# A change to a kernel

A Trainium2 kernel in Tile. Each change is traced through the code before it is run; then its result is given, and at the end why.

## The inputs

From the reference program:

~~~python
D_MODEL = 1024
BATCH = 1
SEQ = 512
DEPTH = 1
PLE_DIM = 256
ROPE_THETA = 500000.0
EPS = 1e-6
NEG_INF = -1e30
MIX_WIDTH = D_MODEL
MLA_V_DIM = 64
MLA_NOPE_DIM = 64
MLA_ROPE_DIM = 32
MLA_QK_DIM = MLA_NOPE_DIM + MLA_ROPE_DIM
MLA_WIDTH = MIX_WIDTH // 2
MLA_HEADS = MLA_WIDTH // MLA_V_DIM
MLA_Q_RANK = 3 * D_MODEL // 8
MLA_KV_RANK = 4 * MLA_V_DIM
Q_BLOCK = 128
DIL_HEAD_DIM = 64
DIL_WIDTH = MIX_WIDTH - MLA_WIDTH
DIL_HEADS = DIL_WIDTH // DIL_HEAD_DIM
DIL_ROT_DIM = DIL_HEAD_DIM // 4
DIL_PATTERNS = ((128, 1), (512, 4), (2048, 16))
IN_SPLITS = (MLA_Q_RANK, MLA_KV_RANK, MLA_ROPE_DIM, DIL_WIDTH, DIL_WIDTH, DIL_WIDTH)
IN_WIDTH = sum(IN_SPLITS)
PEER_KEYS = 128
PEER_EXPERTS = PEER_KEYS * PEER_KEYS
PEER_HEADS = 8
PEER_QDIM = 128
PEER_HALF = PEER_QDIM // 2
PEER_TOPK = 16
PEER_CHUNK = 128
kernel_name = "hybrid_mla_dilswa_peer_encoder"
_first_inputs = setup_inputs
_narrow_inputs = setup_inputs
~~~

The reference program's inputs, by name, type and shape:

~~~text
x: float32 [1, 512, 1024]
p: float32 [1, 1, 512, 256]
g_mix: float32 [1, 1024]
w_in: float32 [1, 1024, 2208]
g_cq: float32 [1, 384]
w_uq: float32 [1, 384, 768]
g_ckv: float32 [1, 256]
w_ukv: float32 [1, 256, 1024]
g_out_mla: float32 [1, 512]
g_out_dil: float32 [1, 512]
w_out: float32 [1, 1024, 1024]
g_ffn: float32 [1, 1024]
w_peer_q: float32 [1, 1024, 1024]
peer_keys1: float32 [1, 128, 64]
peer_keys2: float32 [1, 128, 64]
peer_u: float32 [1, 16384, 1024]
peer_v: float32 [1, 16384, 1024]
g_ple: float32 [1, 1024]
w_ple_gate: float32 [1, 1024, 1024]
w_ple_proj: float32 [1, 256, 1024]
g_final: float32 [1024]
~~~

## The kernel

This version passes the check below. Parts that the changes do not touch are left out, as marked.

~~~python
import math
from contextlib import ExitStack
import numpy as np
import concourse.bass as bass
import concourse.tile as tile
from concourse import mybir
from concourse.masks import make_identity
from concourse._compat import with_exitstack
F32 = mybir.dt.float32
I32 = mybir.dt.int32
U32 = mybir.dt.uint32
BF = mybir.dt.bfloat16
FR = mybir.dt.float32r
AF = mybir.ActivationFunctionType
OP = mybir.AluOpType
AX = mybir.AxisListType
P = 128
T = 512
D = 1024
NT = T // P
NC = D // P
EPS = 1e-6
CQ, CKV, KR = 384, 256, 32
NH = 8
HD = 64
QK = 96
MLA_SCALE = QK ** -0.5
DIL_SCALE = HD ** -0.5
K = 16
NK = 128
HK = NH * K
NEG = -3.0e38
G_MIX, G_CQ, G_CKV, G_OUT, G_PLE, G_FFN = 0, 8, 11, 13, 21, 29
G_COLS = 37
GATHER = 0
DENSE = [1, 2, 3]
ORDER = [1, 2, 3, 0]
LATE = DENSE.index(ORDER[2])
TD = len(DENSE) * P
CH = 32
GI = 4
ROWS = 8
SCB = 2
UB = 3
VB = 3
KE = 16
END = 10
JS = 1
FILL_A, FILL_B, FILL_D = 1.2, 3.0, 2.0
FILL_E = 3.2
PRE = ("gates", ORDER[2], 0)
WD = 0, 0, 0, 0
ED = 0, 0, 0, 0
HB, AB, GY, GP = 4,3,1.3,1
ENDAUTO = 1
MAN = 16
@with_exitstack
def encoder_kernel(ctx, tc, x, xT, pT, w_in, w_uq, w_ukv, w_out, w_pq, keysT, u, v, uT, vB, w_gate, w_proj,
                   gcols, g_ffn, g_final, bias, rope_m, rope_d, out):
    nc = tc.nc
    tok = [slice(t * P, (t + 1) * P) for t in range(NT)]
    perm = ctx.enter_context(tc.tile_pool(name="perm", bufs=1))
    att_s = ExitStack()
    att = att_s.enter_context(tc.tile_pool(name="att", bufs=1, side="right"))
    wk_s = ExitStack()
    wk = wk_s.enter_context(tc.tile_pool(name="wk", bufs=2))
    pj_s = ExitStack()
    pj = pj_s.enter_context(tc.tile_pool(name="pj", bufs=3))
    ps1_s = ExitStack()
    ps1 = ps1_s.enter_context(tc.tile_pool(name="ps1", bufs=2, space=bass.MemoryType.PSUM))
    def t4(shape, name):
        return wk.tile(shape, F32, tag="t4", name=name, bufs=3)
    def t2(shape, name):
        return wk.tile(shape, F32, tag="t2", name=name, bufs=6)
    gc = perm.tile([P, G_COLS], F32, name="gc")
    nc.sync.dma_start(gc, gcols)
    nTh = pj.tile([P, NC, T], FR, name="nTh", bufs=1)
    nTl = pj.tile([P, NC, T], FR, name="nTl", bufs=1)
    WCOLS = {"kv": (CQ, CQ + CKV + KR), "kd": (1184, 1696), "cq": (0, CQ), "qd": (672, 1184), "vd": (1696, 2208)}
    raw = {}
    def load_piece(name, c):
        c0, c1 = WCOLS[name]
        w = pj.tile([P, 512], F32, tag="w", name="w", bufs=3)[:, :c1 - c0]
        nc.sync.dma_start(w, w_in[c * P:(c + 1) * P, c0:c1])
        raw[name, c] = w
    def norm_chunk(c):
        xc = t2([P, T], "xc")
        nc.sync.dma_start(xc, xT[c * P:(c + 1) * P, :])
        g = gc[:, G_MIX + c:G_MIX + c + 1]
        nc.scalar.activation(nTh[:, c, :], xc, AF.Copy, scale=g)
        nc.vector.scalar_tensor_tensor(nTl[:, c, :], xc, g, nTh[:, c, :].bitcast(F32), op0=OP.mult, op1=OP.subtract)
    ident = perm.tile([P, P], F32, name="ident")
    make_identity(nc, ident)
    nhalf = perm.tile([P, 1], F32, name="nhalf")
    nc.gpsimd.memset(nhalf, -0.5)
    io = wk.tile([P, NK], F32, name="io")
    nc.gpsimd.iota(io, pattern=[[1, NK]], base=0, channel_multiplier=0, allow_small_or_imprecise_dtypes=True)
    iob = perm.tile([P, NK], BF, name="iob")
    nc.gpsimd.tensor_copy(iob, io)
    kbd = perm.tile([P, 2, NK], F32, name="kbd")
    nc.gpsimd.memset(kbd, 0.0)
    r1 = perm.tile([P, NT], F32, name="r1")
    eis = [perm.tile([P, HK // 2], I32, name=f"ei{s}") for s in range(2)]
    gts = perm.tile([P, NH, K], F32, name="gts")
    hh = perm.tile([P, HK], F32, name="hh")
    hd = [tc.dram_tile([P, D], F32, name=f"hd{t}") for t in range(NT)]
    xd = [tc.dram_tile([P, NC, P], F32, name=f"xd{t}") for t in range(NT)]
    gD = tc.dram_tile([TD // CH, P, NK * CH], F32, name="gD")
    qz = att.tile([P, NH, P], F32, name="qz")
    nc.gpsimd.memset(qz, 0.0)
    ones = att.tile([P, 1], F32, name="ones")
    nc.gpsimd.memset(ones, 1.0)
    kkT = att.tile([P, NH, T], F32, name="kkT")
    vv = att.tile([P, 2, NT, NH * HD], F32, name="vv")
    kd = att.tile([P, 4, T], F32, name="kd")
    qT = att.tile([P, NH, T], F32, name="qT")
    qd = att.tile([P, 4, T], F32, name="qd")
    def rstd_of(sq, small, src, width, pre=None):
        ss = small.tile([P, 3], F32, tag="ss", name="ss", bufs=8)
        nc.scalar.activation(sq, src, AF.Square, accum_out=ss[:, 0:1], scale=1.0 if pre is None else pre)
        nc.vector.tensor_scalar(ss[:, 1:2], ss[:, 0:1], 1.0 / width, EPS, op0=OP.mult, op1=OP.add)
        nc.gpsimd.tensor_tensor(ss[:, 2:3], ss[:, 1:2], nhalf, op=OP.pow)
        return ss[:, 2:3]
    def junk(width):
        return t2([P, 512], "sq").bitcast(BF)[:, :width]
    def tp1():
        return ps1.tile([P, 4, P], F32, tag="tp", name="tp", bufs=4)
    def mm1():
        return ps1.tile([P, 512], F32, tag="mm", name="mm", bufs=4)
    def proj(ps, lhs, rhs, n):
        for c in range(n):
            nc.tensor.matmul(ps, lhs[:, c, :], rhs[:, c, :], start=(c == 0), stop=(c == n - 1))
    def mul_g(dst, ps, g0, m):
        nc.vector.tensor_mul(dst, ps, gc[:, g0:g0 + m][:, :, None].to_broadcast([P, m, P]))
    def load_w(pool, src, c0, c1, eng, tag="big", bufs=None):
        kc = src.shape[0] // P
        w = pool.tile([P, kc, c1 - c0], F32, tag=tag, name="w", **({"bufs": bufs} if bufs else {}))
        eng.dma_start(w, src[:, c0:c1].rearrange("(c p) n -> p c n", p=P))
        return w
    def row_bc(g, row):
        nc.sync.dma_start(g, bass.AP(tensor=row.tensor, offset=row.offset, ap=[[0, P], [1, D]]))
        return g
    def rope(view, tab, nh, half):
        ab = t2([P, 2, nh, 2 * half], "ab")
        a, b = ab[:, 0], ab[:, 1]
        cos = tab[:, 0, :][:, None, :].to_broadcast([P, nh, 2 * half])
        sin = tab[:, 1, :]
        nc.vector.tensor_mul(a, view, cos)
        nc.vector.tensor_mul(b[:, :, :half], view[:, :, half:],
                             sin[:, :half][:, None, :].to_broadcast([P, nh, half]))
        nc.vector.tensor_mul(b[:, :, half:], view[:, :, :half],
                             sin[:, half:][:, None, :].to_broadcast([P, nh, half]))
        nc.vector.tensor_add(view, a, b)
    def w_step(name, c, acc, c0=0):
        w = raw.pop((name, c))
        n = w.shape[1]
        wh = pj.tile([P, 512], FR, tag="wh", name="wh", bufs=2)[:, :n]
        nc.scalar.activation(wh, w, AF.Copy)
        wl = pj.tile([P, 512], FR, tag="wl", name="wl", bufs=2)[:, :n]
        nc.vector.tensor_sub(wl, w, wh.bitcast(F32))
        return wh, wl
    def mm_step(c, acc, wh, wl):
        for t in range(NT):
            for k, (l, r) in enumerate(((nTl, wh), (nTh, wl), (nTh, wh))):
                nc.tensor.matmul(acc[t], l[:, c, tok[t]], r, start=(c == 0 and k == 0),
                                 stop=(c == NC - 1 and k == 2))
    ckT = pj.tile([P, 2, T], F32, name="ckT", bufs=1)
    krT = pj.tile([KR, T], F32, name="krT", bufs=1)
    cqT = pj.tile([P, 3, T], F32, name="cqT", bufs=1)
    W = {}
# ... lines 171 to 229 left out
    def post_dil(src, dst):
        for t in range(NT):
            rope(src[t].rearrange("p (h d) -> p h d", h=NH)[:, :, :16], rd[:, t], NH, 8)
            if t % 2:
                yield
        for t in range(NT):
            ps = tp1()
            for c in range(4):
                nc.tensor.transpose(ps[:, c, :], src[t][:, c * P:(c + 1) * P], ident)
            nc.scalar.activation(dst[:, :, tok[t]], ps, AF.Copy)
            if t % 2:
                yield
    seq = [(n, c) for n in ("kv", "kd", "cq", "qd", "vd") for c in range(NC)]
    pos_ = [0]
    def prefetch(k):
        for _ in range(k):
            if pos_[0] < len(seq):
                load_piece(*seq[pos_[0]])
                pos_[0] += 1
# ... lines 249 to 252 left out
    rm = pj.tile([P, NT, 2, 32], F32, name="rm", bufs=1)
    rd = pj.tile([P, NT, 2, 16], F32, name="rd", bufs=1)
    def misc_loads():
        nc.sync.dma_start(rm, rope_m.rearrange("(t p) a r -> p t a r", p=P))
        nc.sync.dma_start(rd, rope_d.rearrange("(t p) a r -> p t a r", p=P))
        for a in range(2):
            nc.sync.dma_start(kbd[a * 64:(a + 1) * 64, a, :], keysT[a * 64:(a + 1) * 64, :])
    def r1_of(t):
        xt = t4([P, D], "xt")
        nc.sync.dma_start(xt, x[tok[t], :])
        r = rstd_of(junk(D), wk, xt, D)
        nc.vector.tensor_copy(r1[:, t:t + 1], r)
    posts = []
    def run_posts():
        while posts:
            try:
                next(posts[0])
                return
            except StopIteration:
                posts.pop(0)
    nxt = None
    for gi, name in enumerate(("kv", "kd", "cq", "qd", "vd")):
        n = WCOLS[name][1] - WCOLS[name][0]
        acc = [mm1()[:, :n] for _ in range(NT)]
        for c in range(NC):
# ... lines 278 to 288 left out
            k = gi * NC + c + 1
            nxt = w_step(*seq[k], None) if k < len(seq) else None
            mm_step(c, acc, *cur)
            run_posts()
        if gi == 0:
            W["ukv"] = load_w(pj, w_ukv, 0, NH * 2 * HD, nc.sync, "ukv", 1)
        if gi == 1:
            W["uq"] = load_w(pj, w_uq, 0, NH * QK, nc.sync, "uq", 1)
        if name == "vd":
            for t in range(NT):
                nc.scalar.activation(vv[:, 1, t, :], acc[t], AF.Copy, scale=r1[:, t:t + 1])
        else:
            ev = []
            for t in range(NT):
                e = pj.tile([P, 512], F32, tag="ev", name="ev", bufs=4)[:, :n]
                if name == "qd":
                    nc.vector.tensor_scalar(e, acc[t], r1[:, t:t + 1], -DIL_SCALE, op0=OP.mult, op1=OP.mult)
                elif t % 2:
                    nc.vector.tensor_scalar(e, acc[t], r1[:, t:t + 1], None, op0=OP.mult)
                else:
                    nc.scalar.activation(e, acc[t], AF.Copy, scale=r1[:, t:t + 1])
                ev.append(e)
            posts.append({"kv": lambda: post_latent(ev, 2, G_CKV, ckT, True),
                          "kd": lambda: post_dil(ev, kd),
                          "cq": lambda: post_latent(ev, 3, G_CQ, cqT, False),
                          "qd": lambda: post_dil(ev, qd)}[name]())
            run_posts()
    while posts:
        run_posts()
    pj_s.close()
    ps1_s.close()
    wk_s.close()
    tk_s = ExitStack()
    tk = tk_s.enter_context(tc.tile_pool(name="tk", bufs=1))
    io4 = tk.tile([P, NK, 4], BF, name="io4")
    nc.gpsimd.tensor_copy(io4, iob[:, :, None].to_broadcast([P, NK, 4]))
    wa_s = ExitStack()
    wa = wa_s.enter_context(tc.tile_pool(name="wa", bufs=2))
    ps2_s = ExitStack()
    psum = ps2_s.enter_context(tc.tile_pool(name="psA", bufs=4, space=bass.MemoryType.PSUM))
    def mm_ps():
        return psum.tile([P, 512], F32, tag="mm", name="mm", bufs=3)
    def tp_ps():
        return psum.tile([P, 4, P], F32, tag="tp", name="tp", bufs=2)
    pieces = [(src, q) for _ in ORDER for src in (w_out, w_pq) for q in range(NC)]
    wq = []
    def fetch_w(n=1):
        for _ in range(min(n, len(pieces))):
            src, q = pieces.pop(0)
            w = wa.tile([P, NC, P], F32, tag="wq", name="wq", bufs=4)
            nc.sync.dma_start(w, src[:, q * P:(q + 1) * P].rearrange("(c p) n -> p c n", p=P))
            wq.append(w)
    bg = []
    barred = [PRE]
    def fill(us):
        while us > 0 and bg and bg[0][0] not in barred:
            try:
                us -= next(bg[0][1])
            except StopIteration:
                bg.pop(0)
    cx = {}
    afters = []
    def start(t):
        bias_t = wa.tile([P, T], F32, tag="bias", name="bias_t", bufs=1)
        nc.sync.dma_start(bias_t, bias[tok[t], :])
        cx[t] = {"bias": bias_t, "mT": wa.tile([P, NC, P], F32, tag="mT", name="mT"),
                 "rr": wa.tile([P, 2, 2], F32, tag="rg", name="rg")}
    def place(t):
        for a in range(2):
            b = slice(a * HD, (a + 1) * HD)
            nc.vector.tensor_copy(qz[b].rearrange("p (c a) q -> p c a q", a=2)[:, :, a, :], qd[b, :, tok[t]])
    st = {}
    def scores(g, t, grp, hp):
        prs, pss = [], []
        sm = wa.tile([P, 3, 2], F32, tag="sm", name="sm", bufs=6)
        for a in range(2):
            h = 2 * hp + a
            ps = mm_ps()
            pss.append(ps)
            if grp == 0:
                nc.tensor.matmul(ps, qT[:QK, h, tok[t]], kkT[:QK, h, :], start=True, stop=True)
            else:
                nc.tensor.matmul(ps, qz[:, h, :], kd[:, hp, :], start=True, stop=True)
        for a in range(2):
            ps = pss[a]
            pr = wa.tile([P, T], F32, tag="pr", name="pr", bufs=6)
            nm, sums = sm[:, 0, a:a + 1], sm[:, 1, a:a + 1]
            if grp == 0:
                nc.vector.tensor_reduce(nm, ps, axis=AX.X, op=OP.max, negate=True)
                nc.scalar.activation(pr, ps, AF.Exp, bias=nm, accum_out=sums)
            else:
                nc.vector.tensor_tensor_reduce(out=pr, in0=ps, in1=cx[t]["bias"], scale=1.0, scalar=3.0e38,
                                               op0=OP.add, op1=OP.min, accum_out=nm)
                nc.scalar.activation(pr, pr, AF.Exp, bias=nm, scale=-1.0, accum_out=sums)
            prs.append(pr)
        st[g] = prs, sm
    def weigh(g):
        prs, sm = st[g]
        nc.vector.reciprocal(sm[:, 2, :], sm[:, 1, :])
        for a in range(2):
            if a < WD[g // 8]:
                nc.vector.tensor_scalar(prs[a], prs[a], sm[:, 2, a:a + 1], None, op0=OP.mult)
            else:
                nc.scalar.activation(prs[a], prs[a], AF.Copy, scale=sm[:, 2, a:a + 1])
    def flip(g):
        prT = []
        for a in range(2):
            pt = tp_ps()
            for c in range(NT):
                nc.tensor.transpose(pt[:, c, :], st[g][0][a][:, tok[c]], ident)
            p_ = wa.tile([P, NT, P], F32, tag="prT", name="prT", bufs=2)
            if a < ED[g // 8]:
                nc.vector.tensor_copy(p_, pt)
            else:
                nc.scalar.activation(p_, pt, AF.Copy)
            prT.append(p_)
        st[g] = prT
    def values_(g, t, grp, hp):
        if hp == 0:
            cx[t]["po"] = psum.tile([P, 4, P], F32, tag="po", name="po", bufs=1)
        for c in range(NT):
            for a in range(2):
                h = 2 * hp + a
                nc.tensor.matmul(cx[t]["po"][a * HD:(a + 1) * HD, hp, :], vv[:, grp, c, h * HD:(h + 1) * HD],
                                 st[g][a][:, c, :], start=(c == 0), stop=(c == NT - 1))
        if hp == 3:
            sq = cx[t]["sq"] = wa.tile([P, 4, P], F32, tag="sq", name="sq")
            nc.scalar.activation(sq, cx[t]["po"], AF.Square)
            for c in range(4):
                k = G_OUT + grp * 4 + c
                nc.scalar.activation(cx[t]["mT"][:, grp * 4 + c, :], cx[t]["po"][:, c, :], AF.Copy,
                                     scale=gc[:, k:k + 1])
    def finish(t, grp):
        rr = cx[t]["rr"]
        ss = tp_ps()[:, 0, 0:1]
        for c in range(4):
            nc.tensor.matmul(ss, cx[t]["sq"][:, c, :], ones, start=(c == 0), stop=(c == 3))
        nc.vector.tensor_scalar(rr[:, grp, 0:1], ss, 1.0 / 512, EPS, op0=OP.mult, op1=OP.add)
        nc.gpsimd.tensor_tensor(rr[:, grp, 1:2], rr[:, grp, 0:1], nhalf, op=OP.pow)
        if grp == 1:
            afters.append(after(t, cx[t]["mT"], rr))
    def attention():
        def at(g):
            return g, ORDER[g // 8], g % 8 // 4, g % 4
        NG = 8 * NT
        for g in range(NG + 4):
            if g < NG:
                if g % 8 == 0:
                    start(ORDER[g // 8])
                scores(*at(g))
                yield FILL_A
            if 0 <= g - 4 < NG and g % 4 == 3:
                finish(*at(g - 4)[1:3])
            if 0 <= g - 3 < NG:
                values_(*at(g - 3))
                yield FILL_A
            if 0 <= g - 2 < NG:
                flip(g - 2)
                yield FILL_A
            if g < NG:
                weigh(g)
                if g % 8 == 2:
                    place(ORDER[g // 8])
                yield FILL_A
    t_after = []
    gf_ = []
    def after(t, mT, rr):
        t_after.append(t)
        ht = wa.tile([P, D], F32, tag="ht", name="ht", bufs=1)
        nc.sync.dma_start(ht, x[tok[t], :])
        for s in range(2):
            hs = ht[:, s * 512:(s + 1) * 512]
            pss = [mm_ps() for _ in range(2)]
            for q in range(4):
                w = wq.pop(0)
                for grp in range(2):
                    for c in range(4):
                        nc.tensor.matmul(pss[grp][:, q * P:(q + 1) * P], mT[:, grp * 4 + c, :], w[:, grp * 4 + c, :],
                                         start=(c == 0), stop=(c == 3))
                fetch_w()
                yield
            for grp in range(2):
                nc.vector.scalar_tensor_tensor(hs, pss[grp], rr[:, grp, 1:2], hs, op0=OP.mult, op1=OP.add)
        nc.sync.dma_start(hd[t], ht)
        yield
        sq = wa.tile([P, 4, P], F32, tag="sq", name="sq")
        r = rstd_of(sq.rearrange("p a b -> p (a b)").bitcast(BF), wa, ht, D)
        yield
        if t == GATHER:
            nc.vector.scalar_tensor_tensor(ht, ht, r, gf_[0], op0=OP.mult, op1=OP.mult)
        else:
            nc.vector.tensor_scalar(ht, ht, r, None, op0=OP.mult)
        yield
        yield
        xTt = wa.tile([P, NC, P], F32, tag="xTt", name="xTt", bufs=1)
        for c0 in range(0, NC, 4):
            ps = tp_ps()
            for c in range(4):
                nc.tensor.transpose(ps[:, c, :], ht[:, (c0 + c) * P:(c0 + c + 1) * P], ident)
            if t == GATHER:
                nc.scalar.activation(xTt[:, c0:c0 + 4, :], ps, AF.Copy)
            else:
                mul_g(xTt[:, c0:c0 + 4, :], ps, G_FFN + c0, 4)
        if t == GATHER:
            nc.sync.dma_start(xd[t], ht.rearrange("p (c k) -> p c k", c=NC))
        else:
            nc.sync.dma_start(xd[t], xTt)
        yield
        yield
        while ORDER.index(t) - len(picked) >= SCB:
            fill(0.1)
        sc = tk.tile([P, NH, 2, NK], F32, name="sc", tag="sc", bufs=SCB)
        for s in range(2):
            ps = mm_ps().rearrange("p (h t) -> p h t", h=4)
            for h in range(4):
                w = wq.pop(0)
                for c in range(NC):
                    nc.tensor.matmul(ps[:, h, :], w[:, c, :], xTt[:, c, :], start=(c == 0), stop=(c == NC - 1))
                fetch_w()
                yield
            qp = wa.tile([P, 4, P], F32, tag="sq", name="qp")
            nc.scalar.activation(qp, ps, AF.Copy)
            yield
            for h2 in range(2):
                ps = mm_ps().rearrange("p (h a k) -> p h a k", h=2, a=2)
                for h in range(2):
                    nc.tensor.matmul(ps[:, h], qp[:, 2 * h2 + h, :], kbd, start=True, stop=True)
                hp = 4 * s + 2 * h2
                nc.scalar.activation(sc[:, hp:hp + 2], ps, AF.Copy)
            if s == 0:
                yield
        bg.append((("topk", t), topk(t, sc)))
        if t in DENSE:
            bg.extend((("gates", t, c), gates(t, c)) for c in range(P // CH))
        else:
            bg.append((("dots", t), dots()))
    HH = NH // 2
    def top16(jobs, n):
        reps = [tk.tile([P, NK], F32, tag="rep", name="rep", bufs=4)[:, :n] for _ in jobs]
        for vals, idx, src in jobs:
            nc.vector.max(vals[:, 0:8], src)
        yield len(jobs) * (n / 960 + 0.07)
        for vals, idx, src in jobs:
            nc.vector.max_index(idx[:, 0:8], vals[:, 0:8], src)
        yield len(jobs) * (n / 960 + 0.07)
        for rep, (vals, idx, src) in zip(reps, jobs):
            nc.vector.match_replace(rep, vals[:, 0:8], src, NEG)
        yield len(jobs) * (n / 960 + 0.07)
        for rep, (vals, idx, src) in zip(reps, jobs):
            nc.vector.max(vals[:, 8:16], rep)
        yield len(jobs) * (n / 960 + 0.07)
        for rep, (vals, idx, src) in zip(reps, jobs):
            nc.vector.max_index(idx[:, 8:16], vals[:, 8:16], rep)
        yield len(jobs) * (n / 960 + 0.07)
    NCAND = 80
    def topk(t, sc):
        for s in range(2):
            hs = slice(s * HH, (s + 1) * HH)
            vals = tk.tile([P, 2, HH, K], F32, tag="vals", name="vals")
            idx = tk.tile([P, 2, HH, K], U32, tag="idx", name="idx")
            for h in range(0, HH, 2):
                yield from top16([(vals[:, a, h + b, :], idx[:, a, h + b, :], sc[:, s * HH + h + b, a, :])
                                  for a in range(2) for b in range(2)], NK)
            idb = tk.tile([P, 2, HH, K], BF, tag="idb", name="idb")
            nc.scalar.activation(idb, idx, AF.Copy)
            cand = tk.tile([P, HH, NCAND], F32, tag="cand", name="cand")
            for c0, a0, na, nb in ((0, 0, 1, 16), (16, 1, 7, 8), (72, 8, 8, 1)):
                o_ = cand[:, :, c0:c0 + na * nb].rearrange("p h (a b) -> p h a b", a=na)
                nc.vector.tensor_add(o_, vals[:, 0, :, a0:a0 + na][:, :, :, None].to_broadcast([P, HH, na, nb]),
                                     vals[:, 1, :, 0:nb][:, :, None, :].to_broadcast([P, HH, na, nb]))
            top = tk.tile([P, HH, K], F32, tag="top", name="top")
            pos = tk.tile([P, HH, K], U32, tag="pos", name="pos")
            yield 0.7
            yield from top16([(top[:, h, :], pos[:, h, :], cand[:, h, :]) for h in range(HH)], NCAND)
            ab = decode(pos)
            yield 1.2
            sel = tk.tile([P, 2, HH, K], F32, tag="sel", name="sel")
            for a in range(2):
                eq = tk.tile([P, HH, K, K], BF, tag="eq", name="eq")
                nc.vector.tensor_tensor(eq, ab[:, a][:, :, :, None].to_broadcast([P, HH, K, K]),
                                        iob[:, :K][:, None, None, :].to_broadcast([P, HH, K, K]), op=OP.is_equal)
                nc.vector.tensor_mul(eq, eq, idb[:, a][:, :, None, :].to_broadcast([P, HH, K, K]))
                n = K // 2
                while n > 1:
                    nc.vector.tensor_add(eq[:, :, :, :n], eq[:, :, :, :n], eq[:, :, :, n:2 * n])
                    n //= 2
                nc.vector.tensor_add(sel[:, a], eq[:, :, :, 0], eq[:, :, :, 1])
                yield 2.6
            if t == GATHER:
                nc.vector.scalar_tensor_tensor(eis[s].rearrange("p (h k) -> p h k", h=HH), sel[:, 0], float(NK),
                                               sel[:, 1], op0=OP.mult, op1=OP.add)
                gt = gts[:, hs]
            else:
                if s == 0:
                    i1t = tk.tile([P, 2, NH, K], F32, tag="i1t", name="i1t")
                    gd = tk.tile([P, NH, K], F32, tag="gd", name="gd")
                nc.scalar.activation(i1t[:, :, hs], sel, AF.Copy)
                gt = gd[:, hs]
            nc.vector.tensor_sub(gt, top, top[:, :, 0:1].to_broadcast([P, HH, K]))
            nc.scalar.activation(gt, gt, AF.Exp)
            gs = tk.tile([P, HH], F32, tag="gs", name="gs")
            nc.vector.tensor_reduce(gs, gt, axis=AX.X, op=OP.add)
            nc.vector.reciprocal(gs, gs)
            nc.vector.tensor_mul(gt, gt, gs[:, :, None].to_broadcast([P, HH, K]))
            yield 0.8
        picked.append(t)
        if t in DENSE:
            ids = tk.tile([P, 2, P], BF, tag="ids", name="ids", bufs=2)
            g3 = tk.tile([P, 3, P], BF, tag="g3", name="g3", bufs=2)
            gr = tk.tile([P, 2, P], F32, tag="gr", name="gr")
            sels[t] = ids, g3
            ps = gate_ps[0]()
            for a in range(2):
                nc.tensor.transpose(ps[:, a, :], i1t[:, a].rearrange("p h k -> p (h k)"), ident)
            nc.tensor.transpose(ps[:, 2, :], gd.rearrange("p h k -> p (h k)"), ident)
            nc.scalar.activation(ids, ps[:, :2], AF.Copy)
            nc.scalar.activation(gr[:, 0], ps[:, 2], AF.Copy)
            nc.scalar.activation(g3[:, 0], gr[:, 0], AF.Copy)
            nc.vector.tensor_sub(gr[:, 1], gr[:, 0], g3[:, 0])
            nc.vector.tensor_copy(g3[:, 1], gr[:, 1])
            nc.vector.tensor_sub(g3[:, 2], gr[:, 1], g3[:, 1])
            yield 0.1
    gate_sb = [wa]
    gate_ps = [lambda: psum.tile([P, 4, P], F32, tag="gq", name="gq", bufs=2)]
    sels = {}
    picked = []
    def gates(t, chunk):
        ids, g3 = sels[t]
        pend = []
        stage = gate_sb[0].tile([P, NK, CH], F32, tag="stage", name="stage")
        for m in range(CH // 4 + 2):
            if m < CH // 4:
                q = slice(chunk * CH + 4 * m, chunk * CH + 4 * m + 4)
                hot = gate_sb[0].tile([P, 2, NK, 4], BF, tag="hot", name="hot", bufs=HB)
                nc.vector.tensor_tensor(hot, io4[:, None].to_broadcast([P, 2, NK, 4]),
                                        ids[:, :, q][:, :, None, :].to_broadcast([P, 2, NK, 4]), op=OP.is_equal)
                B = gate_sb[0].tile([P, 3, NK, 4], BF, tag="B", name="B", bufs=AB)
                for e, k0, k1 in ((nc.gpsimd, 0, GP), (nc.vector, GP, 3)):
                    if k1 > k0:
                        e.tensor_mul(B[:, k0:k1], hot[:, 1][:, None].to_broadcast([P, k1 - k0, NK, 4]),
                                     g3[:, k0:k1, q][:, :, None, :].to_broadcast([P, k1 - k0, NK, 4]))
                pend.append((hot, B))
            if m >= 2:
                hot_, B = pend.pop(0)
                ps = gate_ps[0]()
                for k in range(4):
                    for p in range(3):
                        nc.tensor.matmul(ps[:, k, :], B[:, p, :, k], hot_[:, 0, :, k], start=(p == 0), stop=(p == 2))
                q0 = 4 * (m - 2)
                nc.scalar.activation(stage[:, :, q0:q0 + 4], ps.rearrange("p q i -> p i q"), AF.Copy)
            yield GY
        nc.scalar.dma_start(gD[DENSE.index(t) * (P // CH) + chunk], stage.rearrange("p i t -> p (i t)"))
    def decode(pos):
        m = tk.tile([P, 6, HH, K], F32, tag="dec", name="dec")
        ab = tk.tile([P, 2, HH, K], BF, tag="ab", name="ab")
        p3 = tk.tile([P, HH, K], U32, tag="p3", name="p3")
        pf, pg, a1, mx, e = (m[:, k] for k in range(5))
        nc.vector.tensor_copy(pf, pos)
        nc.vector.tensor_scalar(p3, pos, 3, None, op0=OP.logical_shift_right)
        nc.vector.tensor_copy(pg, p3)
        nc.vector.tensor_scalar(a1, pg, -1.0, 0.0, op0=OP.add, op1=OP.max)
        nc.vector.tensor_scalar(mx, pf, -72.0, 0.0, op0=OP.add, op1=OP.max)
        nc.vector.scalar_tensor_tensor(e, pf, 15.5, pg, op0=OP.is_gt, op1=OP.mult)
        nc.vector.scalar_tensor_tensor(e, e, -8.0, pf, op0=OP.mult, op1=OP.add)
        nc.vector.tensor_add(ab[:, 0], a1, mx)
        nc.vector.tensor_sub(ab[:, 1], e, mx)
        return ab
    ndots = [0]
    rows_ = []
    rows_s = ExitStack()
    X0 = []
    def dots():
        h0, xg = X0
        rows_.append(rows_s.enter_context(tc.tile_pool(name="rows", bufs=ROWS)))
        work = [(w, k) for w in range(2) for k in range(HK)]
        pend = []
        for n in range(len(work) + ROWS):
            if n >= ROWS:
                w, k = work[n - ROWS]
                row = pend.pop(0)
                if w == 0:
                    nc.vector.scalar_tensor_tensor(row, row, 1.0, xg, op0=OP.mult, op1=OP.mult,
                                                   accum_out=hh[:, k:k + 1])
                    if k == HK - 1:
                        nc.scalar.activation(hh, hh, AF.Gelu)
                        nc.vector.tensor_mul(hh, hh, gts.rearrange("p h k -> p (h k)"))
                else:
                    nc.vector.scalar_tensor_tensor(h0, row, hh[:, k:k + 1], h0, op0=OP.mult, op1=OP.add)
                ndots[0] += 1
            if n < len(work):
                w, k = work[n]
                row = rows_[0].tile([P, D], F32, name="row")
                s, kk = divmod(k, HK // 2)
                nc.gpsimd.indirect_dma_start(out=row, out_offset=None, in_=v if w else u,
                                             in_offset=bass.IndirectOffsetOnAxis(ap=eis[s][:, kk:kk + 1], axis=0))
                pend.append(row)
            yield 1.2 if n >= ROWS else 0.01
    fetch_w(4)
    def step_after():
        try:
            next(afters[0])
        except StopIteration:
            afters.pop(0)
    for us in attention():
        if afters:
            step_after()
        fill(us)
    att_s.close()
    wr = ctx.enter_context(tc.tile_pool(name="wr", bufs=2, side="right"))
    xTh = wr.tile([P, NC, TD], FR, name="xTh", bufs=1)
    xTl = wr.tile([P, NC, TD], FR, name="xTl", bufs=1)
    raw = {}
    steps = [(i, 0, LATE) for i in range(KE)] + [(i, 0, LATE + 1) for i in range(KE, NK)]
    steps += [(i, LATE, LATE + 1) for i in range(KE)]
    CPT = P // CH
    def load_tab(src, m, tag):
        b = raw[tag, m] = wr.tile([P, D], F32, tag=tag, name=tag, bufs=UB if tag == "u" else VB)
        nc.sync.dma_start(b, src[steps[m][0]])
    def load_g(m):
        i, lo, hi = steps[m]
        if i % GI == 0:
            n = (hi - lo) * CPT
            g = wb.tile([P, TD // CH, GI, CH], F32, tag="g", name="g")
            nc.sync.dma_start(g[:, :n], gD[lo * CPT:hi * CPT, :, i * CH:(i + GI) * CH].rearrange(
                "c p (i t) -> p c i t", i=GI))
            for k in range(GI):
                raw["g", m + k] = g[:, :n, k, :]
    def split(pool, kind, m, bufs):
        w = raw.pop((kind, m))
        hi = pool.tile([P, D], FR, tag=kind + "h", name="hi", bufs=bufs)
        nc.scalar.activation(hi, w, AF.Copy)
        lo = pool.tile([P, D], FR, tag=kind + "l", name="lo", bufs=bufs)
        nc.vector.tensor_sub(lo, w, hi.bitcast(F32))
        return hi, lo
    def split_x(n, xt):
        nc.sync.dma_start(xt, xd[DENSE[n]])
        sl = slice(n * P, (n + 1) * P)
        nc.scalar.activation(xTh[:, :, sl], xt, AF.Copy)
        nc.vector.tensor_sub(xTl[:, :, sl], xt, xTh[:, :, sl].bitcast(F32))
    gf_.append(row_bc(wr.tile([P, D], F32, tag="v", name="gf", bufs=VB), g_ffn))
    for n in range(LATE):
        xt = wr.tile([P, D], F32, tag="u", name="xt", bufs=UB)
# ... lines 731 to 735 left out
    us_ = split(wr, "u", 0, 2)
    while afters:
        step_after()
        fill(FILL_B)
    while bg and bg[0][0] != PRE:
        fill(0.1)
    wa_s.close()
    ps2_s.close()
    psb = ctx.enter_context(tc.tile_pool(name="psb", bufs=2, space=bass.MemoryType.PSUM))
    ps3 = ctx.enter_context(tc.tile_pool(name="ps3", bufs=2, space=bass.MemoryType.PSUM))
    psy_s = ExitStack()
    psy = psy_s.enter_context(tc.tile_pool(name="psy", bufs=1, space=bass.MemoryType.PSUM))
    wb = ctx.enter_context(tc.tile_pool(name="wb", bufs=2, side="right"))
    gp_s = ExitStack()
    gate_sb[0] = gp_s.enter_context(tc.tile_pool(name="gp", bufs=2))
    barred.clear()
    gate_ps[0] = lambda: ps3.tile([P, 4, P], F32, tag="a", name="gq")
    h0 = wb.tile([P, D], F32, name="h0", bufs=1)
    xg = wb.tile([P, D], F32, name="xg", bufs=1)
    X0.extend([h0, xg])
    y = {n: [psy.tile([P, 512], F32, name=f"y{n}{s}") for s in range(2)] for n in range(LATE)}
    def hidden(m, u):
        _, lo, hi = steps[m]
        ps = psb.tile([P, 512], F32, tag="mb", name="h")[:, :(hi - lo) * P]
        ts = slice(lo * P, hi * P)
        for c in range(NC):
            cs = slice(c * P, (c + 1) * P)
            if lo == 0:
                uh, ul = u
                for k, (l, r) in enumerate(((ul, xTh), (uh, xTl), (uh, xTh))):
                    nc.tensor.matmul(ps, l[:, cs], r[:, c, ts], start=(c == 0 and k == 0),
                                     stop=(c == NC - 1 and k == 2))
            else:
                nc.tensor.matmul(ps, u[:, cs], x3[:, c, :], start=(c == 0), stop=(c == NC - 1))
        return ps
    def weights(m, ps):
        n = ps.shape[1]
        w = wb.tile([P, TD], F32, tag="w", name="w", bufs=1)[:, :n]
        nc.scalar.activation(w, ps, AF.Gelu)
        wv = w.rearrange("p (c t) -> p c t", t=CH)
        nc.vector.tensor_mul(wv, wv, raw.pop(("g", m)))
        wh = wb.tile([P, TD], FR, tag="wh", name="wh")[:, :n]
        nc.scalar.activation(wh, w, AF.Copy)
        wl = wb.tile([P, TD], FR, tag="wl", name="wl")[:, :n]
        nc.vector.tensor_sub(wl, w, wh.bitcast(F32))
        return wh, wl
    def values(m, wh, wl, vh, vl):
        i, lo, hi = steps[m]
        for n in range(lo, hi):
            ts = slice((n - lo) * P, (n - lo + 1) * P)
            first = i == (KE if n == LATE else 0) and hi - lo > 1
            last = m == len(steps) - 1 if n == LATE else i == NK - 1
            for k, (l, r) in enumerate(((wl, vh), (wh, vl), (wh, vh))):
                for s in range(2):
                    nc.tensor.matmul(y[n][s], l[:, ts], r[:, s * 512:(s + 1) * 512], start=(first and k == 0),
                                     stop=(last and k == 2))
# ... lines 792 to 795 left out
    x3 = wb.tile([P, NC, P], F32, name="x3", bufs=1)
    tl_ = {}
    def tail_setup():
        tl = tl_["p"] = ctx.enter_context(tc.tile_pool(name="tl", bufs=2))
        wg = tl_["wg"] = tl.tile([P, NC, D], F32, name="wg", bufs=1)
        wpr = tl_["wpr"] = tl.tile([P, 2, D], F32, name="wpr", bufs=1)
        pTs = tl_["pTs"] = tl.tile([P, 2, T], F32, name="pTs", bufs=1)
# ... lines 803 to 813 left out
        for n, t in enumerate(DENSE):
            h = tl_["h"][t] = tl.tile([P, D], F32, tag="h", name="h", bufs=len(DENSE))
            nc.sync.dma_start(h, hd[t])
            yield
    def tail(t):
# ... lines 819 to 826 left out
        n = tl.tile([P, D], F32, tag="n", name="n", bufs=NT)
# ... lines 828 to 830 left out
        gT = tl.tile([P, NC, P], F32, tag="gT", name="gT", bufs=3)
        for c0 in range(0, NC, 4):
            ps = pst.tile([P, 4, P], F32, tag="mt", name="mt")
# ... lines 834 to 840 left out
        def place():
            for s in range(2):
                ps = pst.tile([P, 512], F32, tag="mt", name="pp")
                for c in range(2):
                    nc.tensor.matmul(ps, pTs[:, c, tok[t]], wpr[:, c, hv[s]], start=(c == 0), stop=(c == 1))
                pp.append(ps)
        if late:
            place()
        for s in range(2):
            ps = pst.tile([P, 512], F32, tag="mt", name="pg")
# ... lines 851 to 870 left out
        ss = tl.tile([P, 6], F32, tag="s2", name="s2")
# ... lines 872 to 883 left out
    M = len(steps)
    for m in range(M):
        if m == MAN:
            man.enter_context(tc.manual_schedule())
        if m == KE - 2:
# ... lines 889 to 891 left out
            y[LATE] = [ps3.tile([P, 512], F32, tag="a", name=f"y{LATE}{s}") for s in range(2)]
# ... lines 893 to 899 left out
        ps = hidden(m, us_)
# ... lines 901 to 905 left out
        if m == NK + LATE - 1:
            psy_s.close()
            pst = ctx.enter_context(tc.tile_pool(name="pst", bufs=4, space=bass.MemoryType.PSUM))
# ... lines 909 to 954 left out
_INS = ["x", "xT", "pT", "w_in", "w_uq", "w_ukv", "w_out", "w_pq", "keysT", "u", "v", "uT", "vB", "w_gate", "w_proj",
        "gcols", "g_ffn", "g_final", "bias", "rope_m", "rope_d"]
def _rope_table(rot):
    inv = np.float32(500000.0) ** (-np.arange(0, rot, 2, dtype=np.float32) / np.float32(rot))
    ang = np.arange(T, dtype=np.float32)[:, None] * inv.astype(np.float32)[None, :]
    c, s = np.cos(ang), np.sin(ang)
    return np.stack([np.concatenate([c, c], 1), np.concatenate([-s, s], 1)], axis=1).astype(np.float32)
def _dil_bias():
    i = np.arange(T)
    d = np.abs(i[:, None] - i[None, :])
    cnt = (d <= 64).astype(np.int64) + ((d % 4 == 0) & (d <= 256)) + (d % 16 == 0)
    b = np.full((T, T), 1e30, np.float32)
    b[cnt > 0] = -np.log(cnt[cnt > 0].astype(np.float64))
    return b
def kernel(**inputs):
# ... lines 970 to 973 left out
    def cols(*names):
        return np.concatenate([a[n][0].reshape(-1, P).T for n in names], axis=1)
# ... lines 976 to 1000 left out
    for name in _INS:
        arr = np.ascontiguousarray(arrays[name])
        feed[f"in_{name}_dram"] = arr
        args.append(nc.dram_tensor(f"in_{name}_dram", arr.shape, mybir.dt.from_np(arr.dtype),
                                   kind="ExternalInput").ap())
    args.append(nc.dram_tensor("out_0_dram", (T, D), F32, kind="ExternalOutput").ap())
# ... lines 1007 to 1011 left out
~~~

## The check

Each version is built for the chip and then run in the instruction-level simulator with its race detector on. The run must end, and the outputs must be finite and agree with the reference within bounds. A version can fail by a data race, a semaphore race, a deadlock, NaN or inf, wrong values, a read of memory that it has not written, or a refusal by the build. The simulator fills memory that was never written with NaN and refuses most reads of bytes that still belong to an earlier tile. Tile gives a tile its slot at its first write; tiles of one tag take their slots in the order in which the code first writes them, while other ready work may be reordered; a deadlock over slots is found when the kernel is built.

## Change 1, to the kernel above

~~~diff
--- before.py
+++ after.py
@@ -41,19 +41,21 @@
 GI = 4
 ROWS = 8
 SCB = 2
+IDB = 1
+WQB = 3
 UB = 3
 VB = 3
-KE = 16
+KE = 12
 END = 10
 JS = 1
-FILL_A, FILL_B, FILL_D = 1.2, 3.0, 2.0
+FILL_A, FILL_B, FILL_D = 1.0,3,2
 FILL_E = 3.2
 PRE = ("gates", ORDER[2], 0)
 WD = 0, 0, 0, 0
-ED = 0, 0, 0, 0
-HB, AB, GY, GP = 4,3,1.3,1
+ED = 1, 0, 0, 0
+HB, AB, GY, GP = 4, 3, 1.3, 1
 ENDAUTO = 1
-MAN = 16
+MAN = KE+2
 @with_exitstack
 def encoder_kernel(ctx, tc, x, xT, pT, w_in, w_uq, w_ukv, w_out, w_pq, keysT, u, v, uT, vB, w_gate, w_proj,
                    gcols, g_ffn, g_final, bias, rope_m, rope_d, out):
@@ -320,6 +322,8 @@
     wk_s.close()
     tk_s = ExitStack()
     tk = tk_s.enter_context(tc.tile_pool(name="tk", bufs=1))
+    iok = tk.tile([P, K, K], BF, name="iok")
+    nc.gpsimd.tensor_copy(iok, iob[:, :K, None].to_broadcast([P, K, K]))
     io4 = tk.tile([P, NK, 4], BF, name="io4")
     nc.gpsimd.tensor_copy(io4, iob[:, :, None].to_broadcast([P, NK, 4]))
     wa_s = ExitStack()
@@ -335,7 +339,7 @@
     def fetch_w(n=1):
         for _ in range(min(n, len(pieces))):
             src, q = pieces.pop(0)
-            w = wa.tile([P, NC, P], F32, tag="wq", name="wq", bufs=4)
+            w = wa.tile([P, NC, P], F32, tag="wq", name="wq", bufs=WQB)
             nc.sync.dma_start(w, src[:, q * P:(q + 1) * P].rearrange("(c p) n -> p c n", p=P))
             wq.append(w)
     bg = []
@@ -549,8 +553,10 @@
             for h in range(0, HH, 2):
                 yield from top16([(vals[:, a, h + b, :], idx[:, a, h + b, :], sc[:, s * HH + h + b, a, :])
                                   for a in range(2) for b in range(2)], NK)
-            idb = tk.tile([P, 2, HH, K], BF, tag="idb", name="idb")
-            nc.scalar.activation(idb, idx, AF.Copy)
+            idb = []
+            for a in range(2):
+                idb.append(tk.tile([P, HH, K, K], BF, tag="idb", name="idb", bufs=IDB))
+                nc.scalar.activation(idb[a], idx[:, a][:, :, :, None].to_broadcast([P, HH, K, K]), AF.Copy)
             cand = tk.tile([P, HH, NCAND], F32, tag="cand", name="cand")
             for c0, a0, na, nb in ((0, 0, 1, 16), (16, 1, 7, 8), (72, 8, 8, 1)):
                 o_ = cand[:, :, c0:c0 + na * nb].rearrange("p h (a b) -> p h a b", a=na)
@@ -565,15 +571,15 @@
             sel = tk.tile([P, 2, HH, K], F32, tag="sel", name="sel")
             for a in range(2):
                 eq = tk.tile([P, HH, K, K], BF, tag="eq", name="eq")
-                nc.vector.tensor_tensor(eq, ab[:, a][:, :, :, None].to_broadcast([P, HH, K, K]),
-                                        iob[:, :K][:, None, None, :].to_broadcast([P, HH, K, K]), op=OP.is_equal)
-                nc.vector.tensor_mul(eq, eq, idb[:, a][:, :, None, :].to_broadcast([P, HH, K, K]))
+                nc.vector.tensor_tensor(eq, ab[:, a][:, :, None, :].to_broadcast([P, HH, K, K]),
+                                        iok[:, None].to_broadcast([P, HH, K, K]), op=OP.is_equal)
+                nc.vector.tensor_mul(eq, eq, idb[a])
                 n = K // 2
                 while n > 1:
-                    nc.vector.tensor_add(eq[:, :, :, :n], eq[:, :, :, :n], eq[:, :, :, n:2 * n])
+                    nc.vector.tensor_add(eq[:, :, :n], eq[:, :, :n], eq[:, :, n:2 * n])
                     n //= 2
-                nc.vector.tensor_add(sel[:, a], eq[:, :, :, 0], eq[:, :, :, 1])
-                yield 2.6
+                nc.vector.tensor_add(sel[:, a], eq[:, :, 0], eq[:, :, 1])
+                yield 2.0
             if t == GATHER:
                 nc.vector.scalar_tensor_tensor(eis[s].rearrange("p (h k) -> p h k", h=HH), sel[:, 0], float(NK),
                                                sel[:, 1], op0=OP.mult, op1=OP.add)
@@ -683,7 +689,7 @@
                                              in_offset=bass.IndirectOffsetOnAxis(ap=eis[s][:, kk:kk + 1], axis=0))
                 pend.append(row)
             yield 1.2 if n >= ROWS else 0.01
-    fetch_w(4)
+    fetch_w(WQB)
     def step_after():
         try:
             next(afters[0])
~~~

### Trace

1. The diff in order.
- Constants: `IDB = 1` and `WQB = 3` are new. `KE` goes 16→12, `FILL_A` 1.2→1.0, `ED[0]` 0→1, and `MAN` 16→`KE+2` = 14.
- `tk` pool: new `iok` `[P, K, K]` BF, written by gpsimd from `iob`.
- `fetch_w`: tag `wq` has `bufs=WQB` (4→3), with the initial `fetch_w(WQB)`.
- `topk`: `idb` was one tile `[P, 2, HH, K]`. It is now two tiles `[P, HH, K, K]` of one tag `idb`, `bufs=IDB`, both written by ScalarE before `cand`.
- `topk`: `eq` has its K axes swapped, reads `iok` and `idb[a]`, and is folded along axis 2. The yield goes 2.6→2.0.

2. `iok` and the swapped fold. `iok[p, k, j] = iob[p, k] = k`. With HH=4 and K=16, `eq[h, k, j]` is 1 where `ab[h, j] == k`. `idb[a][h, k, j] = idx[a, h, k]`, from `idx[:, a][:, :, :, None].to_broadcast(...)`. The product is nonzero at one k, and the fold adds axis 2 halves: n=8 gives [:8]+[8:16], then 4, then 2, and the last add takes rows 0 and 1 into `sel[:, a]`, shape `[P, HH, K]`. Output and first input are the same elements, and the second input is disjoint. Integers below 128 are exact in bf16. `iob` is written long before, in `perm`. The values are right.

3. Operands. ScalarE reads `idx` (U32, SBUF) with a step-0 last dim, and writes BF to SBUF. GpSimd reads and writes SBUF only. `ED[0] = 1` makes `if a < ED[g // 8]` true for a=0 and g 0..7, so `nc.vector.tensor_copy(p_, pt)` copies one PSUM bank to SBUF fp32. VectorE may read PSUM. These are legal.

4. `wq` at three slots. `fetch_w(3)` fills three. Each consumer does `w = wq.pop(0)`, its matmuls, then `fetch_w()`. Trip 1: w0 is popped and read, then w3 is fetched into w0's slot, whose readers all precede it in the code. There are 4 × 2 × 8 = 64 pieces. Each `after` pops 8 for `w_out` and 8 for `w_pq`, hence 64 pops, the last ones with `pieces` empty. The list never runs dry, because each pop but the tail is followed by a fetch. This closes.

5. `KE = 12`. `steps` has 12 + 116 + 12 = 140 entries. `load_g` fires at `i % GI == 0`: at i=0, 4, 8, then i=12 (m=12, still a multiple of 4), and for the last section at m=128, 132, 136 with i=0, 4, 8. Every group lies inside one (lo, hi) section. In `values`, n=2 starts at `i == KE` with `hi - lo > 1`, which is m=12, and ends at m=139. n=0 and 1 start at i=0 and stop at i=127. The accumulation flags are consistent.

6. `m == KE - 2` is now m=10. There `y[LATE]` takes two tiles of `ps3` tag `a`, the tag that `gate_ps[0]` also uses after the attention phase. Could gates of t=3 still need it? Lines 889 to 891 and 893 to 899, just around it, are left out, so whether the gates are drained there is not visible. That suspicion stays unproven either way.

7. Fill order. `bg` receives topk(1), gates(1)×4, topk(2), gates(2)×4, topk(3), gates(3)×4, topk(0), dots. `PRE = ("gates", 3, 0)` holds everything after topk(3) until `barred.clear()`, so topk(0) is traced after that, among the steps of the main loop. The `while ORDER.index(t) - len(picked) >= SCB` guard needs one topk picked for t=3 and two for t=0. All of those stand before PRE, so a smaller `FILL_A` only moves work later.

8. The two `idb` tiles. For one `s`:
`idb.append(tk.tile([P, HH, K, K], BF, tag="idb", name="idb", bufs=IDB))`
`nc.scalar.activation(idb[a], ...)`
Trip a=0: the first write takes the only slot. Trip a=1: the first write needs that slot again. It is free only when idb[0]'s last reader is done, and that reader is `nc.vector.tensor_mul(eq, eq, idb[a])` at a=0. This stands after the `cand` adds, `yield 0.7`, five yields of `top16`, `decode` and `yield 1.2`. So the write of idb[1] stands in the code before the instruction that frees its slot. In the former code one `idb` tile was written per `s`, and all its readers preceded the next write.

9. Is that alone a cycle? The mul for a=0 needs idb[0], `iok` and `ab`; none of these needs idb[1]. Under free reordering ScalarE's write of idb[1] can be held back and placed after the mul, with other ready work passing it. So for topk(1), topk(2), topk(3), traced under the automatic schedule, a legal order exists. At the next `s`, idb[0] follows idb[1]'s mul in the code, so it adds nothing.

10. Does every topk lie under the automatic schedule? `if m == MAN: man.enter_context(tc.manual_schedule())` now fires at m=14, whose name says the order is the author's. Cost of topk(0) per `s`: the first two `top16` cost 2 × 5 × 4 × 0.203 = 8.1; then 0.7, 5 × 0.61 = 3.1, 1.2, 4.0 and 0.8, about 18 in all. Gates of t=3 come first, 4 × 10 × 1.3 = 52. If they are finished only at m=10, and each step gives about 2 to 3.2 of fill, s=0 reaches `idb` near m=13 or 14 and s=1, 26 after the start, near m=18 to 23. Without a drain topk(0) comes later still. Unless left-out lines drain it early, at least one `idb` pair falls past m=14.

11. Follow that case. With written order kept, ScalarE's FIFO holds the write of idb[1], waiting on the mul for a=0. Between them the code yields 0.7 + 3.1 + 1.2 = 5.0, more than one step's fill, so a main-loop step is traced in between. That step has `nc.scalar.activation(w, ps, AF.Gelu)` on ScalarE, then `nc.vector.tensor_mul(wv, wv, ...)` on VectorE. The Gelu sits behind idb[1] on ScalarE, VectorE's multiply waits for the Gelu, and the mul for a=0 sits behind that multiply. The loop is closed: idb[1] → mul(a=0) → `tensor_mul(wv)` → Gelu → idb[1]. The Trainium skill states ScalarE and VectorE queues are strict FIFO, so no later instruction passes.

12. Space. `idb` grows 256→2048 bytes, `iok` adds 512, and `wq` gives back 4096 while `wa` is open. In the main loop `tk` holds 2304 more, against pools partly unseen, so the total cannot be formed.

13. Weighing. The value changes, the `wq` ring and the `KE` indices hold. The deciding fault is one `idb` slot for two tiles that are both written before either is read. It is survivable where instructions may be reordered, and a cycle where order is kept, which topk(0) very probably meets. The remaining doubt is what the left-out lines drain and how manual order treats slots. The forecast is a deadlock over the `idb` slot, found at build.

Verdict before the run: it deadlocks (chance of passing: 27 in 100).

### Result

The version deadlocked.

~~~text
DeadlockException: Deadlock detected!
Tile row_7825 (needed by I-7828, InstDMACopy from kernel.py::688) is waiting for a slot of tag 'row' (without tag= or offset=, a tile's tag is its name) of pool 'rows' (bufs=8); all of that tag's slots are held by row_7792, row_7796, row_7800, row_7804, row_7808, row_7812, row_7816, row_7820.
Tile u_7656 (needed by I-7657, InstDMACopy from kernel.py::712) is waiting for a slot of tag 'u' (without tag= or offset=, a tile's tag is its name) of pool 'wr' (bufs=3); all of that tag's slots are held by u_7408, u_7488, u_7570.
Tile idb_7473 (needed by I-7474, InstActivation from kernel.py::559) is waiting for a slot of tag 'idb' (without tag= or offset=, a tile's tag is its name) of pool 'tk' (bufs=1); all of that tag's slots are held by idb_7471.
If the tiles on a line above must be live at the same time, raise bufs= for their tag or give some of them another tag.
  line 1013, in kernel: with _tile.TileContext(nc) as tc:
~~~

## Trying a fix

Step 8 found this fault and step 11 its closing. On the message's third line, `idb_7473`, needed by activation I-7474, waits for the one `idb` slot held by `idb_7471`, the a=0 tile whose `tensor_mul` comes later. The `u` and `row` lines are likely stalls behind it. Each tile must be written after the previous reader; moving the write into the loop does this without more space.

~~~diff
--- before.py
+++ after.py
@@ -554,8 +554,4 @@
                 yield from top16([(vals[:, a, h + b, :], idx[:, a, h + b, :], sc[:, s * HH + h + b, a, :])
                                   for a in range(2) for b in range(2)], NK)
-            idb = []
-            for a in range(2):
-                idb.append(tk.tile([P, HH, K, K], BF, tag="idb", name="idb", bufs=IDB))
-                nc.scalar.activation(idb[a], idx[:, a][:, :, :, None].to_broadcast([P, HH, K, K]), AF.Copy)
             cand = tk.tile([P, HH, NCAND], F32, tag="cand", name="cand")
             for c0, a0, na, nb in ((0, 0, 1, 16), (16, 1, 7, 8), (72, 8, 8, 1)):
@@ -571,8 +567,10 @@
             sel = tk.tile([P, 2, HH, K], F32, tag="sel", name="sel")
             for a in range(2):
+                idb = tk.tile([P, HH, K, K], BF, tag="idb", name="idb", bufs=IDB)
+                nc.scalar.activation(idb, idx[:, a][:, :, :, None].to_broadcast([P, HH, K, K]), AF.Copy)
                 eq = tk.tile([P, HH, K, K], BF, tag="eq", name="eq")
                 nc.vector.tensor_tensor(eq, ab[:, a][:, :, None, :].to_broadcast([P, HH, K, K]),
                                         iok[:, None].to_broadcast([P, HH, K, K]), op=OP.is_equal)
-                nc.vector.tensor_mul(eq, eq, idb[a])
+                nc.vector.tensor_mul(eq, eq, idb)
                 n = K // 2
                 while n > 1:
~~~

Each `idb` write now follows the multiply that read the previous tile, so one slot suffices even in written order. `idx` is read later, but still before the next `s` writes it, and the values are unchanged. The space total equals that of the failing version, which may not yet have been tested for fit. The other risk is a hidden fault from `KE = 12` around the left-out lines near `m == KE - 2`. A pass is likely. Chance of passing: 77 in 100.

The patched version passed the check.

The pass confirms that the one-slot `idb` wait was the fault and that the rest of the change passes with it; the patched version was not run on a chip. The patch cures the fault for the check. It gives up both early `idb` writes: the second now waits for the first multiply. "Each tile must be written after the previous reader" holds for one slot; two slots would also serve, for 2048 bytes more.

## Why change 1 failed

The rule comes from the message and from Tile's slot rule: when tiles of one tag are all written in the code before the first one's last read, it takes as many slots as there are tiles for every write to go ahead in written order. With fewer, a write waits for a reader that stands after it. Reordering can survive that wait, but ordered work between the two can close a cycle. The earlier passing kernel had one `idb` tile per `s`, with all its readers before the next write.

On a chip. The build stops while the instructions are being ordered, so no program exists and nothing reaches a chip.

The trace in hindsight. Steps 8 and 9 decided it: the slot, and why free reordering could survive it. Step 11 adds the ordered work between write and reader. The count of step 7 holds: `ORDER.index(3)` is 2 and `ORDER.index(0)` is 3, so with `SCB` 2 the guard needs one topk picked and then two. The pass of the patched version, which keeps `KE = 12` and `MAN = KE+2`, shows that neither is a fault once the `idb` wait is gone, and settles steps 6 and 12 for that version. The Gelu path of step 11 and the timing of step 10 lean on left-out lines and are not confirmed by the message, so the try's words that step 11 found the closing say more than the run shows.

To carry over. When several tiles of one tag are written before the first one's last reader, count the tiles live together against `bufs`. If there are more tiles than slots, check whether ordered work stands between the write that must wait and the reader that frees its slot.
